# A change to a kernel

A Trainium2 kernel in raw Bass. Each change is traced through the code before it is run; then its result is given, and at the end why.

## The inputs

From the reference program:

~~~python
D_MODEL = 1024
BATCH = 1
SEQ = 1024
DEPTH = 1
CHUNK = 64
Q_BLOCK = 128
HEAD_DIM = 64
N_HEADS_A = 8
N_HEADS_B = 8
IDX_HEADS = 8
IDX_DIM = 64
TOPK_MAX = 256
ROPE_DIM = HEAD_DIM // 4
ROPE_THETA = 500000.0
N_GROUPS = 4
EXPERTS_PER_GROUP = 8
N_EXPERTS = N_GROUPS * EXPERTS_PER_GROUP
TOPK_IN_GROUP = 2
D_EXPERT = 512
EXPERT_BLOCK = 128
RMS_EPS = 1e-6
NEG_INF = -1e30
ATTN_SCALE = HEAD_DIM ** -0.5
IDX_SCALE = IDX_DIM ** -0.5
W_IN_SPLITS = (N_HEADS_A * HEAD_DIM, HEAD_DIM, HEAD_DIM, IDX_HEADS * IDX_DIM, IDX_DIM, IDX_HEADS,
               N_HEADS_B * HEAD_DIM, N_HEADS_B * HEAD_DIM, N_HEADS_B * HEAD_DIM, N_HEADS_B,
               D_MODEL, D_MODEL)
W_IN_COLS = sum(W_IN_SPLITS)
kernel_name = 'hybrid_dsa_fox_hiermoe_adaln_block'
_drawn_inputs = setup_inputs
def setup_inputs(seed: int = 0) -> dict:
    key = jax.random.key(seed)
    ks = jax.random.split(key, 24)
    L, D = DEPTH, D_MODEL
    def nrm(k, shape, scale):
        return jax.random.normal(k, shape, jnp.float32) * scale
    x = nrm(ks[0], (BATCH, SEQ, D), 1.0)
    c = nrm(ks[1], (BATCH, D), 1.0)
    start = jax.random.randint(ks[2], (BATCH, 1), 0, 64, dtype=jnp.int32) * CHUNK
    positions = (start + jnp.arange(SEQ, dtype=jnp.int32)[None, :]).astype(jnp.int32)
    return {
        'x': x,
        'c': c,
        'positions': positions,
        'w_mod': nrm(ks[3], (L, D, 6 * D), D ** -0.5),
        'b_mod': nrm(ks[4], (L, 6 * D), 0.02),
        'g_mix': 1.0 + nrm(ks[5], (L, D), 0.02),
        'w_in': nrm(ks[6], (L, D, W_IN_COLS), D ** -0.5),
        'b_forget': 2.0 + nrm(ks[7], (L, N_HEADS_B), 0.5),
        'w_out_a': nrm(ks[8], (L, N_HEADS_A * HEAD_DIM, D), (N_HEADS_A * HEAD_DIM) ** -0.5),
        'w_out_b': nrm(ks[9], (L, N_HEADS_B * HEAD_DIM, D), (N_HEADS_B * HEAD_DIM) ** -0.5),
        'w_out': nrm(ks[10], (L, D, D), D ** -0.5),
        'g_ffn': 1.0 + nrm(ks[11], (L, D), 0.02),
        'w_group': nrm(ks[12], (L, D, N_GROUPS), D ** -0.5),
        'b_group': nrm(ks[13], (L, N_GROUPS), 0.01),
        'w_router': nrm(ks[14], (L, D, N_EXPERTS), D ** -0.5),
        'b_router': nrm(ks[15], (L, N_EXPERTS), 0.01),
        'w_e_gate': nrm(ks[16], (L, N_EXPERTS, D, D_EXPERT), D ** -0.5),
        'w_e_up': nrm(ks[17], (L, N_EXPERTS, D, D_EXPERT), D ** -0.5),
        'w_e_down': nrm(ks[18], (L, N_EXPERTS, D_EXPERT, D), D_EXPERT ** -0.5),
        'g_final': 1.0 + nrm(ks[19], (D,), 0.02),
    }
def setup_inputs(seed=0):
    import zlib
    import numpy as np
    out = dict(_drawn_inputs(seed))
    spreads = {}
    factors = {'b_group': 6.754, 'b_router': 4.293, 'g_final': 2.839}
    for name, (base, spread) in spreads.items():
        noise = np.random.default_rng([zlib.crc32(name.encode()), seed]).standard_normal(out[name].shape)
        drawn = base * np.exp(spread * noise) if base else spread * noise
        out[name] = __import__('jax').numpy.asarray(drawn.astype(out[name].dtype))
    for name, factor in factors.items():
        out[name] = (out[name] * factor).astype(out[name].dtype)
    return out
~~~

## The kernel

This version passes the check below. Parts that the changes do not touch are left out, as marked.

~~~python
from contextlib import ExitStack
import numpy as np
import concourse.bass as bass
from concourse import mybir
F32 = mybir.dt.float32
F32R = mybir.dt.float32r
BF16 = mybir.dt.bfloat16
F16 = mybir.dt.float16
I32 = mybir.dt.int32
ALU = mybir.AluOpType
ACT = mybir.ActivationFunctionType
AX = mybir.AxisListType
ds = bass.ds
P = 128
D = 1024
S = 1024
KT = D // P
TT = S // P
HD = 64
NH = 8
PAIRS = NH // 2
# ... lines 22 to 26 left out
NG, EPG = 4, 8
NE = NG * EPG
# ... lines 29 to 38 left out
BLOCKS = (S * NSEL // TB + NE + AHEAD - 1) // AHEAD * AHEAD
# ... lines 40 to 42 left out
ORDER = [g * EPG + e for e in range(EPG) for g in range(NG)]
EPS = 1e-6
NEG = -1e30
U = 1024
# ... lines 47 to 55 left out
UNITS = [("b", p, b) for p in range(PAIRS) for b in range(TT - 1, -1, -1)]
UNITS += [("a", p, b) for p in range(PAIRS) for k in range(TT // 2) for b in (TT - 1 - k, k)]
N_B, N_U = PAIRS * TT, 2 * PAIRS * TT
# ... lines 59 to 61 left out
LAST_CHUNK = {k: c for c, (k, a) in enumerate(CHUNKS)}
# ... lines 63 to 68 left out
SPLIT_AT[N_U - TT + 3] = 6
# ... lines 70 to 82 left out
N_GATES = 4 + 2 * (KT - 1)
QA_BANKS = (6, 7, 4, 5, 0, 1, 2, 3)
MOD_ROWS = {(1, 0): (0, 1), (1, 1): (2, 3), (2, 0): (4, 5), (6, 0): (6, 7)}
CUM_AT, CUM_TURNED_AT = 2, 4
PT = 8
def key_groups(n):
    b = UNITS[n][2]
    return [range(k, min(k + 2, b + 1)) for k in range(0, b + 1, 2)]
# ... lines 91 to 96 stand in the diff
    def __init__(self, sem):
        self.sem, self.n, self.i, self.per, self.n0 = sem, 0, None, 0, 0
    def up(self, ins, by=1):
        ins.then_inc(self.sem, by)
        self.n += by
        return self.now()
    def now(self):
        return self.n if self.i is None else self.i * self.per + self.n
# ... lines 105 to 110 left out
def build(nc, x, c, positions, w_mod, b_mod, g_mix, w_in, b_forget, w_out_a, w_out_b, w_out, g_ffn,
# ... lines 112 to 121 left out
    mod_d = nc.dram_tensor("mod_rows", (4, D), F32).ap()
    with ExitStack() as ctx:
# ... lines 124 to 127 left out
        ident = sb("ident", [P, P])
        upper = sb("upper", [P, P])
        ones = sb("ones", [P, P])
        small = sb("small", [P, 600])
        with nc.sbuf_tensor("arena", [P, 51 * U], F32) as arena:
# ... lines 133 to 144 left out
        def at(u, n, shape=None):
            a = arena[:, int(u * U):int(u * U) + n]
            if shape is not None:
                names = " ".join(f"a{k}" for k in range(len(shape)))
                a = a.rearrange(f"p ({names}) -> p {names}", **{f"a{k}": s for k, s in enumerate(shape)})
            return a
        def fr(u, n, shape=None):
# ... lines 152 to 155 left out
            if shape is not None:
                names = " ".join(f"a{k}" for k in range(len(shape)))
                a = a.rearrange(f"p ({names}) -> p {names}", **{f"a{k}": s for k, s in enumerate(shape)})
            return a
        ps = ctx.enter_context(nc.psum_tensor("ps", [P, 8, 512], F32))
        used = [0]
        def sm(n, shape=None):
            a = small[:, used[0]:used[0] + n]
            used[0] += n
            if shape is not None:
                names = " ".join(f"a{k}" for k in range(len(shape)))
                a = a.rearrange(f"p ({names}) -> p {names}", **{f"a{k}": s for k, s in enumerate(shape)})
# ... lines 168 to 173 left out
        ssq = sm(TT)
        rstd = sm(TT)
        wi = sm(TT * NH, [TT, NH])
# ... lines 177 to 180 left out
        h_lo4, h_hi4 = ([fr(u + 4 * half, 4 * U, [4, KT, P]) for half in range(2)] for u in (0, 16))
# ... lines 182 to 207 left out
        late = used[0]
# ... lines 209 to 216 left out
        assert used[0] - late >= TT * (NG + NE)
# ... lines 218 to 235 left out
        lg = [[at(16 + 2 * k + z, U) for z in range(2)] for k in range(4)]
# ... lines 237 to 243 left out
        gt1, sh2, a2, gt2 = acc[2:6]
# ... lines 245 to 251 left out
        o_lo = [[[half_tile(o_at[g][kt] + half / 2) for kt in range(4)] for g in range(2)] for half in range(2)]
# ... lines 253 to 257 left out
        m_at = [(8, 8.5), (9, 9.5)] + [(37.5, 38.5), (39.5, 40.5)] * 3
        m_hi = [[half_tile(u).rearrange("p (k n) -> p k n", n=P) for u in us] for us in m_at]
        m_lo = [fr(16 + kt, U) for kt in range(KT)]
        x1 = [at(u, U) for u in (34, 35, 41, 28, 30, 31, 32, 33)]
        xf = [at(t, U) for t in range(TT)]
        ytmp = at(42, U)
        sqj = at(44, 512).bitcast(BF16)
# ... lines 265 to 271 stand in the diff
            a = at(doff[0] / U, n, shape)
            doff[0] += n
            return a
        gmx, kmin, pgr, v1, v2, ee = (dsp(TT) for _ in range(6))
        g12 = dsp(2 * TT, [2, TT])
        key4, oh4, ex4 = (dsp(TT * NG, [TT, NG]) for _ in range(3))
        ein, key8 = (dsp(TT * EPG, [TT, EPG]) for _ in range(2))
        oh8 = [dsp(TT * EPG, [TT, EPG]) for _ in range(2)]
        em = dsp(TT * NE, [TT, NE])
        ohe = [dsp(TT * NE, [TT, NE]) for _ in range(2)]
        mb, mx, later = (dsp((TT + 1) * NE // 2).bitcast(BF16).rearrange("q (e t) -> q e t", t=TT + 1) for _ in range(3))
        strict = dsp(P // 2).bitcast(BF16)
        oneb = dsp(P // 2).bitcast(BF16)
        nbi, nbf, pst, pend = (dsp(NE) for _ in range(4))
        i4, i8 = dsp(NG), dsp(EPG)
# ... lines 287 to 301 left out
        run_end, run_at, run_len = (upper[:, k * NE:(k + 1) * NE].bitcast(I32) for k in range(3))
        n_used = upper[:, 3 * NE:3 * NE + 1].bitcast(I32)
# ... lines 304 to 314 left out
        idx_g = [ones[:, 40 + q:41 + q].bitcast(I32) for q in range(AHEAD)]
        idx_s = [ones[:, 48 + 2 * q:50 + 2 * q].bitcast(I32) for q in range(AHEAD)]
# ... lines 317 to 332 left out
        mod_out = sem("mod_out")
# ... lines 334 to 342 left out
        x1_ok = sem("x1_ok")
        yt_ok = sem("yt_ok")
        h2_ok = sem("h2_ok")
        h2_out = [sem(f"h2_out{z}") for z in range(2)]
        h2t_ps = sem("h2t_ps")
        h2t_ok = sem("h2t_ok")
        r_in = sem("r_in")
        lg_ps = sem("lg_ps")
        lg_ok = sem("lg_ok")
# ... lines 352 to 387 left out
        lg_done = sem("lg_done")
# ... lines 389 to 404 left out
        dve_chain = sem("dve_chain")
# ... lines 406 to 410 left out
        ssq_ok = sem("ssq_ok")
        ms_ok = sem("ms_ok")
        sqrt_ok = sem("sqrt_ok")
# ... lines 414 to 440 left out
        def _(sp):
# ... lines 442 to 447 left out
            sp.dma_start(bfb, b_forget[0:1, :].to_broadcast([P, NH])).then_inc(p_in, 16)
            for k in range(4):
                sp.dma_start(mod1[k], w_mod_v[:, k % 2 * 4:k % 2 * 4 + 4, k // 2 * D:(k // 2 + 1) * D]).then_inc(mod_in[k], 16)
            for k in range(2):
                kts = slice(4 * k, 4 * k + 4)
                sp.dma_start(wcat[:, kts, 0:W_F], w_in_v[:, kts, C_KA:C_KA + W_F]).then_inc(wi_in[k], 16)
            sp.dma_start(wcat[:, :, W_F:W_N], w_in_v[:, :, C_F:C_F + NH], allow_slow_non_contiguous=True).then_inc(wi_in[1], 16)
            def slot_load(s):
                for j, col in enumerate(SLOT_COLS[s]):
# ... lines 457 to 473 left out
            def bias_rows(p):
                for z in range(2):
                    sp.dma_start(bias[p % 2][z], cum_d[2 * p + z:2 * p + z + 1, :].to_broadcast([P, S])).then_inc(row_in[p % 2], 16)
# ... lines 477 to 483 left out
            for s in GATE_SLOTS:
# ... lines 485 to 499 left out
                if s == 7:
                    sp.wait_ge(mrow_ok, 10)
                    sp.dma_start(mod_d.rearrange("(o j) d -> o (j d)", o=1), at(45, 4 * U)[0:1, :]).then_inc(mod_out, 16)
            for k, s in enumerate(QA_SLOTS):
                sp.wait_ge(qa_ps, TT * k + TT)
                slot_load(s + 2)
            for p, s in enumerate(QK_SLOTS):
                sp.wait_ge(raw_ps, 2 * p + 2)
                if s + 2 < SLOTS:
                    slot_load(s + 2)
            sp.wait_ge(v_ps, 5)
            bias_rows(1)
            for p in range(1, PAIRS - 1):
                sp.wait_ge(lg_done, 2 * TT * p)
                bias_rows(p + 1)
            sp.wait_ge(pv_done, GROUP_AT[N_B])
# ... lines 516 to 521 stand in the diff
                    sp.dma_start(w_raw[z][:, g * 512:(g + 1) * 512].rearrange("q (t n) -> q t n", t=4),
                                 w[0].rearrange("(t q) n -> q t n", q=P)[:, :, m * P:(m + 1) * P]).then_inc(wo_in[z], 16)
            def gates_back(u):
                m, half = u % KT, u // KT
                for g in range(2):
                    sp.dma_start(gates[u % 4][:, g, :], gate_d[g * KT + m][:, half * 512:half * 512 + 512]).then_inc(gate_in[u % 4], 16)
            def weights_out(n):
                for k in range(2):
                    kts = slice(4 * k, 4 * k + 4)
# ... lines 531 to 535 left out
            sp.wait_ge(lg_done, 2 * N_U)
# ... lines 537 to 549 left out
            for t in range(TT):
                if t == 4:
                    sp.wait_ge(mg_done, 2 + N_G)
                sp.dma_start(x1[t], x_v[t]).then_inc(x_in[t], 16)
            sp.dma_start(wgr[:, :, 0:NG], w_group[0].rearrange("(t q) n -> q t n", q=P), allow_slow_non_contiguous=True).then_inc(r_in, 16)
            sp.dma_start(wgr[:, :, NG:NG + NE], w_router[0].rearrange("(t q) n -> q t n", q=P), allow_slow_non_contiguous=True).then_inc(r_in, 16)
            sp.dma_start(bgr[:, 0:NG], b_group[0:1, :].to_broadcast([P, NG])).then_inc(r_in, 16)
            sp.dma_start(bgr[:, NG:NG + NE], b_router[0:1, :].to_broadcast([P, NE])).then_inc(r_in, 16)
# ... lines 558 to 568 left out
            for t in range(TT):
                sp.wait_ge(x1_ok, 2 * t + 2)
                sp.dma_start(y_d[t * P:(t + 1) * P, :], x1[t]).then_inc(x1_out, 16)
                sp.wait_ge(h2_ok, 2 * t + 2)
                sp.dma_start(h2_d[t * P:(t + 1) * P, :], h2[t % 2]).then_inc(h2_out[t % 2], 16)
            sp.wait_ge(x1_ok, 2 * TT)
            sp.dma_start(gfin, g_final.rearrange("(o n) -> o n", o=1).to_broadcast([P, D])).then_inc(gf_in, 16)
            sp.wait_ge(y_ps, 2 * TT)
# ... lines 577 to 582 stand in the diff
            weights_gu(2, 2)
            sp.wait_ge(table_ok, 2)
            weights_dn(2, 2)
            sp.wait_ge(used_ok, 1)
            def next_expert(c, e):
                free = sp.value_load(run_end[0:1, e - SETS:e - SETS + 1], min_val=1, max_val=BLOCKS)
                sp.wait_ge(gu_ps, free)
                weights_gu(c, e)
                sp.wait_ge(down_ps, free)
                weights_dn(c, e)
            for e in range(SETS, NE):
# ... lines 594 to 602 left out
        def _(pool):
            chain = Tally(pool_chain)
            def link(ins):
                pool.wait_ge(pool_chain, chain.up(ins))
# ... lines 607 to 610 left out
            pool.memset(ident[:], 0.0).then_inc(pool_chain, 1)
            pool.memset(upper[:], 1.0).then_inc(pool_chain, 1)
            pool.memset(ones[:], 1.0).then_inc(consts, 1)
            chain.n = 2
            pool.wait_ge(pool_chain, 2)
            pool.affine_select(out=ident[:], in_=ident[:], compare_op=ALU.not_equal, fill=1.0, base=0,
# ... lines 617 to 621 left out
            pool.wait_ge(ssq_ok, TT)
            pool.wait_ge(modp_ok, 1)
            pool.memset(at(45, 4 * U), 0.0).then_inc(consts, 1)
            for t in range(TT):
# ... lines 626 to 628 left out
                for j, col in enumerate((P_KI, P_KA)):
# ... lines 630 to 633 left out
                chain.up(pool.tensor_scalar(wi[:, t, :], kraw[t % 2][:, P_WI:P_WI + NH], float(np.float32(NH ** -0.5)), None, ALU.mult))
                pool.wait_ge(pool_chain, chain.now())
# ... lines 636 to 640 left out
            for n in range(N_B):
                _, p, b = UNITS[n]
                if n % TT == 0:
                    pool.wait_ge(row_in[p % 2], 32 * (p // 2 + 1))
                else:
                    pool.wait_ge(lg_done, 2 * n)
                for z in range(2):
                    diagonal = bias[p % 2][z][:, b * P:(b + 1) * P]
                    pool.affine_select(out=diagonal, in_=diagonal, compare_op=ALU.is_ge, fill=NEG, base=0,
# ... lines 650 to 655 stand in the diff
            chain.up(pool.memset(oneb, 1.0))
            link(pool.memset(later, 1.0))
            chain.up(pool.memset(later[:, :, 0:1], 0.0))
            chain.up(pool.iota(i4, [[1, NG]], base=0, channel_multiplier=0, allow_small_or_imprecise_dtypes=True))
            chain.up(pool.iota(i8, [[1, EPG]], base=0, channel_multiplier=0, allow_small_or_imprecise_dtypes=True))
            chain.up(pool.iota(ib, [[1, ROWS]], base=0, channel_multiplier=0, allow_small_or_imprecise_dtypes=True))
            chain.up(pool.iota(iq, [[0, NT], [1, TB]], base=0, channel_multiplier=0, allow_small_or_imprecise_dtypes=True))
# ... lines 663 to 666 left out
            for z in range(2):
                pool.wait_ge(h2_out[z], 16 * TT // 2)
# ... lines 669 to 704 left out
        def _(act):
            act.wait_ge(mrow_ps, 1)
            act.activation(sil, ps[:, 7, 16:16 + KT], ACT.Exp, scale=-1.0).then_inc(silu_e, 1)
            def square(t):
                act.wait_ge(x_in[t], 16)
                if t >= 2:
                    act.wait_ge(ssq_ok, t - 1)
                act.activation(sq_out[t % 2], xs[:, t, :], ACT.Square, accum_out=ssq[:, t:t + 1]).then_inc(ssq_ok, 1)
# ... lines 713 to 716 left out
            for t in range(TT):
                if t + 1 < TT:
                    square(t + 1)
                act.wait_ge(ms_ok, t + 1)
                act.activation(rstd[:, t:t + 1], ssq[:, t:t + 1], ACT.Sqrt).then_inc(sqrt_ok, 1)
# ... lines 722 to 724 left out
            for i, bank in enumerate((6, 4)):
# ... lines 726 to 729 left out
            for kt in (0, 3, 6):
                for half in range(2):
                    act.activation(hT4[half][:, :, kt, :], hT4[half][:, :, kt, :], ACT.Identity, bias=sh1[:, kt:kt + 1], scale=a1[:, kt:kt + 1]).then_inc(xt_act, 1)
            act.wait_ge(ang_ok, 1)
            act.activation(sin2[:, :, 0, :], angr, ACT.Sin).then_inc(sin_ok, 1)
            act.activation(cos2[:, :, 0, :], angr, ACT.Sin, scale=0.5).then_inc(sin_ok, 1)
# ... lines 736 to 762 left out
            def positive(c):
                k, a = CHUNKS[c]
                for z in range(2):
# ... lines 766 to 773 left out
                    act.activation(relu[n % 3][:, a:e], ps[:, CHUNK_BANKS[c % 3][z], 0:e - a], ACT.Relu, scale=float(HD ** -0.5)).then_inc(relu_ok, 1)
# ... lines 775 to 793 left out
            def qa_copy(q):
                act.wait_ge(qa_ps, q + 1)
                if q == 0:
                    act.wait_ge(mod_out, 16)
# ... lines 798 to 802 left out
            def raw_out(p, j):
                k = 2 * p + j
                act.wait_ge(raw_ps, k + 1)
                act.activation(raw[p][j], ps[:, 2 * (k % 2):2 * (k % 2) + 2, :].rearrange("p a n -> p (a n)"), ACT.Copy,
                               scale=float(HD ** -0.5) if j == 1 else 1.0).then_inc(raw_ok, 1)
# ... lines 808 to 812 left out
            def exps(n):
                b = UNITS[n][2]
                for z in range(2):
                    buf, u = lg[n % 4][z][:, 0:WB[b]], 2 * (n % TT) + z
                    act.wait_ge(lg_done, 2 * n + z + 1)
                    act.activation(buf, buf, ACT.Exp, bias=nmax[:, u:u + 1], scale=-1.0, accum_out=rs[:, u:u + 1]).then_inc(p_done, 1)
# ... lines 819 to 824 left out
            def high_o(j, half):
                g, kt = O_ORDER[j]
                if half == 0:
                    act.wait_ge(o_done, (kt + 1) * TT if g == 1 else N_B + (kt + 1) * TT)
                act.activation(o_hi[half][g][kt], oT[g][kt][:, half * 512:half * 512 + 512], ACT.Copy).then_inc(hhi_ok, 1)
# ... lines 830 to 842 left out
            act.activation(fl, fe, ACT.Exp, scale=-1.0).then_inc(f_exp, 1)
# ... lines 844 to 853 left out
            for k, s in enumerate(QA_SLOTS):
# ... lines 855 to 860 left out
            for p, s in enumerate(QK_SLOTS):
# ... lines 862 to 870 left out
            for n in range(-LEAD, N_U):
# ... lines 872 to 874 left out
                if n + LEAD < N_U:
# ... lines 876 to 898 left out
                    for kt in (2 * (u - KT - 3), 2 * (u - KT - 3) + 1):
                        high_out(kt, 0)
            act.wait_ge(yab_ps, N_G - 1)
            high_m(0)
            high_m(1)
            for kt in range(KT):
                high_out(kt, 1)
# ... lines 906 to 929 stand in the diff
            act.activation(ee, ee, ACT.Exp).then_inc(g_e, 1)
            act.wait_ge(used_ok, 1)
            used = act.value_load(n_used[0:1, :], min_val=1, max_val=BLOCKS)
            def xt_copy(b, read):
                act.wait_ge(rows_ps, b + 1)
                if read is not None:
                    act.wait_ge(gu_ps, read)
# ... lines 937 to 963 left out
            for t in range(TT):
                act.wait_ge(x_in[t], 48)
                if t >= 1:
                    act.wait_ge(ssq_ok, 2 * TT + t)
                act.activation(sqj, xf[t], ACT.Square, accum_out=ssq[:, t:t + 1]).then_inc(ssq_ok, 1)
                act.wait_ge(ms_ok, 2 * TT + t + 1)
                act.activation(rstd[:, t:t + 1], ssq[:, t:t + 1], ACT.Sqrt).then_inc(sqrt_ok, 1)
        @block.tensor
        def _(pe):
            pe.wait_ge(consts, 3)
            pe.wait_ge(c_in, 16)
            pe.transpose(ps[:, 7, 16:16 + KT], rows_c[0:KT, :], ident[0:KT, 0:KT]).then_inc(mrow_ps, 1)
            for t in range(TT):
                pe.wait_ge(xn_ok, t + 1)
                for h in range(2):
                    if t >= 3:
                        pe.wait_ge((xt_act, xt_dve)[h], t - 2)
                    for j in range(4):
                        kt = 4 * h + j
                        m = pe.transpose(ps[:, (2 * t + h) % 6, j * P:(j + 1) * P], xs[:, t, kt * P:(kt + 1) * P], ident[:])
                    m.then_inc(xt_ps, 1)
            pe.wait_ge(sil_ok, 2)
            pe.transpose(ps[:, 7, 32:56], rows_bg[0:24, :], ident[0:24, 0:24])
            pe.transpose(ps[:, 7, 56:56 + TT], rows_f[0:TT, :], ident[0:TT, 0:TT]).then_inc(mrow_ps, 1)
            for i, bank in enumerate((6, 4)):
# ... lines 989 to 995 left out
                for h in range(2):
                    pe.wait_ge((acc_ok, mrow_ok)[h], i + 1)
                    for k in range(8 * i + 4 * (1 - h), 8 * i + 4 * (1 - h) + 4):
                        if h == 0:
                            m = pe.matmul(ps[:, 7, k:k + 1], acc[i][:, (k % KT) * P:(k % KT + 1) * P], ones[:, 0:1], start=True, stop=True)
                        else:
                            m = pe.matmul(ps[:, 7, k:k + 1], mrow[i][0:1, k % 4 * P:(k % 4 + 1) * P], ones[0:1, 0:1], start=True, stop=True)
# ... lines 1003 to 1019 left out
            def turn(t):
# ... lines 1021 to 1026 left out
                for j in range(4):
                    pe.transpose(ps[:, 4 + t % 2, j * P:(j + 1) * P], q[:, j * P:(j + 1) * P], ident[:])
                for j in range(2):
                    m = pe.transpose(ps[:, 6 + t % 2, j * P:(j + 1) * P], ktm[t % 2][:, j, :], ident[:])
                m.then_inc(it_ps, 1)
            def index_scores(c):
# ... lines 1033 to 1042 left out
                for z in range(2):
                    half = slice(z * HD, (z + 1) * HD)
                    pe.matmul(ps[:, CHUNK_BANKS[c % 3][z], 0:e - a], qiT[half, pair, blk * P:(blk + 1) * P],
                              kT[half, 0, a:e], start=True, stop=True).then_inc(rel_ps, 1)
# ... lines 1047 to 1058 left out
            def by_tokens(s, j, kt, bank, half):
                cols = slice(kt * P, (kt + 1) * P)
                return three_products(ps[:, bank, :].rearrange("p (t n) -> p t n", t=4), slot_hi(s, j)[:, cols], slot_lo(s, j)[:, cols],
                                      h_hi4[half][:, :, kt, :], h_lo4[half][:, :, kt, :], kt == 0, kt == KT - 1)
# ... lines 1063 to 1068 left out
            def piece(g, kt):
                j, half = g // 2, g % 2
                if kt == 0:
                    pe.wait_ge(slot_rest, j + 1)
                    pe.wait_ge(h_rest, 4 * half + 4)
# ... lines 1074 to 1077 left out
                m = by_tokens(0, j, kt, 6 + g % 2, half)
# ... lines 1079 to 1086 left out
            def running_gates():
# ... lines 1088 to 1090 left out
                pe.matmul(ps[:, 6, 0:TT * NH], ones[:], fx.rearrange("p a b -> p (a b)"), start=False, stop=True).then_inc(cum_ps, 1)
            def running_gates_turned():
                pe.wait_ge(cum_sb, 1)
                for t in range(TT):
                    m = pe.transpose(ps[0:NH, 6 + t // 4, (t % 4) * P:(t % 4 + 1) * P], cum[:, t, :], ident[:])
                m.then_inc(cum_ps, 1)
            def gate(m, j):
# ... lines 1098 to 1101 left out
                for kt in range(KT):
                    for half in range(2):
                        x = by_tokens(m, j, kt, 2 * (k % 3) + half, half)
                x.then_inc(gate_ps, 1)
            def mod_row(n):
# ... lines 1107 to 1113 left out
                pe.matmul(ps[0:1, 6 + n % 2, :], ones[:, 0:1], acc[2 + n // 2][:, n % 2 * 512:n % 2 * 512 + 512], start=True, stop=True).then_inc(mrow_ps, 1)
# ... lines 1115 to 1125 left out
            def qa_turn(r):
# ... lines 1127 to 1129 left out
                for j in range(2):
                    for i in range(2):
                        m = pe.transpose(ps[:, 4 + r % 2, (2 * j + i) * P:(2 * j + i + 1) * P],
                                         atm[2 * r + i].rearrange("p h d -> p (h d)")[:, j * P:(j + 1) * P], ident[:])
                m.then_inc(qat_ps, 1)
            def raw_tile(p, j):
# ... lines 1136 to 1141 left out
                for kt in range(KT):
                    for half in range(2):
                        m = by_tokens(KT + 2 + p, j, kt, 2 * (k % 2) + half, half)
# ... lines 1145 to 1156 left out
            def scores(n):
                kind, p, b = UNITS[n]
                if kind == "b":
                    q, k = raw[p]
                    if n == 0:
                        pe.wait_ge(raw_ok, 2 * PAIRS)
                else:
# ... lines 1164 to 1175 stand in the diff
                if f == 0:
                    pe.wait_ge(n_done, 2 * n + 2)
                if k == 0:
                    pe.wait_ge(v_ok, 8)
                if k >= 3:
                    pe.wait_ge(pt_copied, k - 2)
                for i, kb in enumerate(keys):
                    for z in range(2):
                        m = pe.transpose(ps[:, turn_bank(k), (2 * i + z) * P:(2 * i + z + 1) * P], lg[n % 4][z][:, kb * P:(kb + 1) * P], ident[:])
                m.then_inc(t_done, 1)
            def values(n, f):
                kind, p, b = UNITS[n]
# ... lines 1188 to 1191 left out
                for i, kb in enumerate(keys):
# ... lines 1193 to 1215 left out
            for n in range(-LEAD, N_U + 1):
                groups = len(key_groups(n)) if 0 <= n < N_U else 0
                for f in range(min(groups, 3)):
                    turn_p(n, f)
                if n + LEAD < N_U:
# ... lines 1221 to 1228 left out
            pe.wait_ge(o_done, N_U)
            for u in range(N_G):
                half, z, bank = u // KT, u % 4, 2 * (u % 4)
                pe.wait_ge(mg_done, max(2, u - 1))
                pe.wait_ge(wlo_ok, u + 1)
                for g in (1, 0):
                    pe.wait_ge(hlo_ok, SPLIT_DONE * (half + 1) - (4 if g == 1 and half == 0 else 0))
                    for kt in range(4):
                        rows = slice(g * 512 + kt * P, g * 512 + (kt + 1) * P)
                        m = three_products(ps[:, bank + g, :], w_hi[z][:, rows], w_lo[z][:, rows],
                                           o_hi[half][g][kt], o_lo[half][g][kt], kt == 0, kt == 3)
# ... lines 1240 to 1263 stand in the diff
                    if r >= 2:
                        pe.wait_ge(yt_ok, 2 * (r - 2) + n + 1)
                    pe.wait_ge(hlo_ok, max(WOUT_DONE[n], M_DONE[r]))
                    rows = slice(r * P, (r + 1) * P)
                    for kt in range(KT):
                        m = three_products(ps[:, 2 * (r % 2) + n, :], m_hi[r][kt // 4][:, kt % 4, :], m_lo[kt][:, rows],
                                           wout_hi[n][kt], wout_lo[n][kt], kt == 0, kt == KT - 1)
# ... lines 1271 to 1279 left out
            ranks = ps[:, 0, 0:TT * NE].rearrange("q (e t) -> q e t", t=TT)
            pe.matmul(ranks, strict, mb[:, :, 1:TT + 1], start=True, stop=False)
            pe.matmul(ranks, oneb, mx[:, :, 0:TT], start=False, stop=True)
            pe.matmul(ps[:, 1, 0:NE], oneb, mx[:, :, TT], start=True, stop=True).then_inc(rank_ps, 1)
# ... lines 1284 to 1294 left out
            def rows_turned(b):
                pe.wait_ge(xg_ok, b + 1)
                rows_t = xrow.rearrange("r (p t) -> r t p", t=NX)
                for t in range(NX):
                    m = pe.transpose(ps[:, 0, t * P:(t + 1) * P], rows_t[:, t, :], ident[:])
# ... lines 1300 to 1307 left out
            def hidden_turned(b):
                pe.wait_ge(hid_ok, b + 1)
                hid_t = hid.rearrange("r (p t) -> r t p", t=NH_T)
                for t in range(NH_T):
                    m = pe.transpose(ps[:, 4, t * P:(t + 1) * P], hid_t[:, t, :], ident[:])
# ... lines 1313 to 1358 left out
            with pe.Fori(0, (NE - 2) // SETS) as i:
# ... lines 1360 to 1362 left out
            last = NE - 1
# ... lines 1364 to 1368 left out
        def _(dve):
            chain = Tally(dve_chain)
            def link(ins):
                dve.wait_ge(dve_chain, chain.up(ins))
# ... lines 1373 to 1399 left out
            def mean(t):
                dve.wait_ge(ssq_ok, t + 1)
                dve.tensor_scalar(ssq[:, t:t + 1], ssq[:, t:t + 1], 1.0 / D, EPS, ALU.mult, ALU.add).then_inc(ms_ok, 1)
# ... lines 1403 to 1408 left out
            for t in range(TT):
                if t + 1 < TT:
                    mean(t + 1)
                dve.wait_ge(sqrt_ok, t + 1)
                link(dve.reciprocal(rstd[:, t:t + 1], rstd[:, t:t + 1]))
                dve.tensor_scalar(xs[:, t, :], xs[:, t, :], rstd[:, t:t + 1], None, ALU.mult).then_inc(xn_ok, 1)
# ... lines 1415 to 1431 left out
            for kt in range(KT):
                if kt % 3:
                    for half in range(2):
                        dve.tensor_scalar(hT4[half][:, :, kt, :], hT4[half][:, :, kt, :], a1[:, kt:kt + 1], sh1[:, kt:kt + 1], ALU.mult, ALU.add).then_inc(xt_dve, 1)
# ... lines 1436 to 1438 left out
            dve.wait_ge(dve_chain, chain.now())
# ... lines 1440 to 1462 left out
            for t in range(TT):
# ... lines 1464 to 1469 left out
                cs = cos2[:, t].rearrange("p a b -> p (a b)").unsqueeze(1)
                sn = sin2[:, t].rearrange("p a b -> p (a b)").unsqueeze(1)
                chain.up(dve.tensor_tensor(tq[:, 0], q, cs.to_broadcast([P, NH, ROPE]), ALU.mult))
                chain.up(dve.tensor_tensor(tq[:, 1], q, sn.to_broadcast([P, NH, ROPE]), ALU.mult))
                chain.up(dve.tensor_tensor(tk[:, 0], k, cs.to_broadcast([P, 2, ROPE]), ALU.mult))
                link(dve.tensor_tensor(tk[:, 1], k, sn.to_broadcast([P, 2, ROPE]), ALU.mult))
# ... lines 1476 to 1509 left out
            for n in range(N_IU):
# ... lines 1511 to 1514 left out
                if h == 0:
                    dve.tensor_scalar(s_blk, relu[n % 3][:, 0:w], wi[:, blk, h:h + 1], None, ALU.mult).then_inc(score_ok, 1)
                else:
                    dve.wait_ge(score_ok, n)
                    dve.scalar_tensor_tensor(s_blk, relu[n % 3][:, 0:w], wi[:, blk, h:h + 1], s_blk, ALU.mult, ALU.add).then_inc(score_ok, 1)
# ... lines 1520 to 1528 left out
            dve.wait_ge(dve_chain, chain.now())
            scb = [sc[:, MOFF[b]:MOFF[b] + WB[b]] for b in range(B0, TT)]
            def count_block(op, thr, b):
                if b >= 2:
                    dve.wait_ge(dve_chain, chain.now() - 1)
                chain.up(dve.tensor_scalar(junk[b % 2][:, 0:WB[B0 + b]], scb[b], thr(b), None, op, ALU.add,
                                           accum_out=cnt[:, b:b + 1]))
            def count(op, thr):
                for b in range(NSB):
                    count_block(op, thr, b)
                dve.wait_ge(dve_chain, chain.now())
# ... lines 1540 to 1553 left out
            def bit_set():
                link(dve.tensor_tensor(cand.bitcast(I32), thr_bits.bitcast(I32), bitt.bitcast(I32).to_broadcast([P, NSB]), ALU.bitwise_or))
# ... lines 1556 to 1558 left out
            def bit_keep():
                dve.wait_ge(dve_chain, chain.now())
# ... lines 1561 to 1563 left out
            def largest(n):
                kind, p, b = UNITS[n]
                w = WB[b]
                dve.wait_ge(qk_done, n + 1)
                if n >= 4:
                    dve.wait_ge(t_done, GROUP_AT[n - 3])
                else:
                    dve.wait_ge(v_ps, n + 5)
                for z in range(2):
                    u = 2 * (n % TT) + z
                    if kind == "b":
                        added = bias[p % 2][z][:, 0:w]
# ... lines 1576 to 1582 stand in the diff
                u = 2 * (n % TT)
                dve.wait_ge(p_done, 2 * n + 2)
                dve.reciprocal(rinv[:, u:u + 2], rs[:, u:u + 2]).then_inc(r_ok, 1)
            def scaled(n):
                b = UNITS[n][2]
                dve.wait_ge(r_ok, n + 1)
                for z in range(2):
                    buf, u = lg[n % 4][z][:, 0:WB[b]], 2 * (n % TT) + z
                    dve.tensor_scalar(buf, buf, rinv[:, u:u + 1], None, ALU.mult).then_inc(n_done, 1)
            def out(n):
                kind, p, b = UNITS[n]
# ... lines 1594 to 1596 left out
            def signs_back():
# ... lines 1598 to 1600 left out
                dve.wait_ge(dve_chain, chain.now())
# ... lines 1602 to 1611 left out
            def rope_a(q):
# ... lines 1613 to 1615 left out
                cs = cos2[:, t].rearrange("p a b -> p (a b)").unsqueeze(1)
                sn = sin2[:, t].rearrange("p a b -> p (a b)").unsqueeze(1)
                chain.up(dve.tensor_tensor(tq[:, 0], part_q, cs.to_broadcast([P, 4, ROPE]), ALU.mult))
                link(dve.tensor_tensor(tq[:, 1], part_q, sn.to_broadcast([P, 4, ROPE]), ALU.mult))
# ... lines 1620 to 1627 left out
            for s in range(1, SLOTS):
                at_room += room[s]
                while k < len(steps) and (at_cost + steps[k][0] / 2) * sum(room.values()) <= at_room * sum(c for c, _ in steps):
                    at_cost += steps[k][0]
                    parts[s].append(steps[k][1])
                    k += 1
            assert k == len(steps)
            for s in range(1, SLOTS):
# ... lines 1636 to 1649 left out
                    for j in range(2):
                        low_slot(s + 1, j)
                if s == KT + 1:
                    for q in range(TT):
                        rope_a(q)
                if KT + 2 <= s < KT + 4:
                    for q in range(TT + 4 * (s - KT - 2), TT + 4 * (s - KT - 2) + 4):
                        rope_a(q)
# ... lines 1658 to 1664 stand in the diff
                g, kt = O_ORDER[j]
                dve.wait_ge(hhi_ok, split.n + 1)
                split.up(dve.tensor_tensor(o_lo[half][g][kt], oT[g][kt][:, half * 512:half * 512 + 512], o_hi[half][g][kt].bitcast(F32), ALU.subtract))
            def low_w(u):
                dve.wait_ge(whi_ok, u + 1)
                dve.tensor_tensor(w_lo[u % 4], w_raw[u % 4], w_hi[u % 4].bitcast(F32), ALU.subtract).then_inc(wlo_ok, 1)
            for n in range(-LEAD, N_U + 2):
                if n >= 2:
                    out(n - 2)
                if n + LEAD < N_U:
                    largest(n + LEAD)
                if 0 <= n + LEAD - 1 < N_U:
# ... lines 1677 to 1684 left out
            dve.wait_ge(dve_chain, chain.now())
# ... lines 1686 to 1689 left out
            def low_m(t):
                rows = slice(t * P, (t + 1) * P)
# ... lines 1692 to 1696 left out
            for u in range(N_G):
# ... lines 1698 to 1709 left out
                    chain.up(dve.tensor_tensor(e[:, g, :], e[:, g, :], ps[:, bank + g, :], ALU.mult))
                dve.wait_ge(dve_chain, chain.now())
                dve.tensor_tensor(mT[:, u % KT, u // KT * 512:u // KT * 512 + 512], e[:, 0, :], e[:, 1, :], ALU.add).then_inc(mg_done, 1)
            low_m(0)
            low_m(1)
            for kt in range(KT):
                low_out(kt, 1)
# ... lines 1717 to 1725 stand in the diff
                    dve.wait_ge(y_ps, Y_ORDER.index((t, n)) + 1)
                    if t >= 1:
                        dve.wait_ge(x1_ok, 2 * (t - 1) + n + 1)
                    dve.tensor_tensor(ytmp[:, cols], ps[:, 2 * (t % 2) + n, :], gt1[:, cols], ALU.mult).then_inc(yt_ok, 1)
                    if n == 0:
                        dve.wait_ge(x_in[t], 32)
                    dve.wait_ge(yt_ok, 2 * t + n + 1)
# ... lines 1733 to 1757 stand in the diff
                link(dve.tensor_tensor(key, vals, top.unsqueeze(2).to_broadcast([P, TT, n]), ALU.is_equal))
                link(dve.scalar_tensor_tensor(key, key, -2.0 * n, iota.unsqueeze(1).to_broadcast([P, TT, n]), ALU.mult, ALU.add))
                link(dve.tensor_reduce(kmin, key, AX.X, ALU.min))
                link(dve.tensor_tensor(onehot, key, kmin.unsqueeze(2).to_broadcast([P, TT, n]), ALU.is_equal))
            for k in range(NT):
                chain.up(dve.memset(part[k * TB:(k + 1) * TB, :], float(k - NT)))
            chain.up(dve.memset(mb[:, :, 0:1], 0.0))
            first_of_max(grp, NG, gmx, key4, i4, oh4)
            dve.tensor_tensor(ex4, grp, gmx.unsqueeze(2).to_broadcast([P, TT, NG]), ALU.subtract).then_inc(g_sub, 1)
            em4 = em.rearrange("q t (e g) -> q t g e", g=NG)
            link(dve.tensor_tensor(em4, exl.rearrange("q t (g e) -> q t g e", g=NG),
                                   oh4.unsqueeze(3).to_broadcast([P, TT, NG, EPG]), ALU.mult))
            link(dve.tensor_reduce(ein, em.rearrange("q t (e g) -> q t e g", g=NG), AX.X, ALU.add))
# ... lines 1771 to 1774 left out
            for k in range(2):
                chain.up(dve.tensor_tensor(ohe[k].rearrange("q t (e g) -> q t g e", g=NG), oh4.unsqueeze(3).to_broadcast([P, TT, NG, EPG]),
                                           oh8[k].unsqueeze(2).to_broadcast([P, TT, NG, EPG]), ALU.mult))
            dve.wait_ge(dve_chain, chain.now())
# ... lines 1779 to 1782 left out
            link(dve.tensor_reduce(pgr, ex4, AX.X, ALU.add))
# ... lines 1784 to 1789 left out
            link(dve.tensor_scalar(nbi.bitcast(I32), ps[:, 1, 0:NE], float(TB - 1), None, ALU.add))
# ... lines 1791 to 1796 left out
            link(dve.tensor_tensor(em, ps[:, 0, 0:TT * NE].rearrange("q (e t) -> q t e", t=TT), pst.unsqueeze(1).to_broadcast([P, TT, NE]), ALU.add))
            for k in range(2):
                chain.up(dve.tensor_tensor(ohe[k], ohe[k], em, ALU.mult))
            dve.wait_ge(dve_chain, chain.now())
            for k in range(2):
                chain.up(dve.tensor_reduce(dstf[:, k, :], ohe[k], AX.X, ALU.add))
            dve.wait_ge(dve_chain, chain.now())
# ... lines 1804 to 1806 left out
            def one_hot(out, iota, index, n, items):
                return dve.tensor_tensor(out, iota.unsqueeze(1).to_broadcast([P, items, n]),
                                         index.unsqueeze(2).to_broadcast([P, items, n]), ALU.is_equal)
            def over_blocks(out, what):
                return dve.tensor_tensor(out, owned, what.unsqueeze(2).to_broadcast([P, 2 * TT, ROWS]), ALU.mult)
            link(one_hot(owned, ib, slot_b, ROWS, 2 * TT))
            chain.up(over_blocks(named, tokf.rearrange("q k t -> q (k t)")))
            for k in range(2):
                half = slice(k * TT, (k + 1) * TT)
                m = one_hot(in_slot[:, half, :], iq, slot_q[:, half], P, TT)
# ... lines 1817 to 1823 left out
            link(dve.tensor_copy(n_used, pend[:, NE - 1:NE]))
# ... lines 1825 to 1840 left out
            dve.wait_ge(dve_chain, chain.now())
# ... lines 1842 to 1875 left out
            for t in range(TT):
                dve.wait_ge(ssq_ok, 2 * TT + t + 1)
                dve.tensor_scalar(ssq[:, t:t + 1], ssq[:, t:t + 1], 1.0 / D, EPS, ALU.mult, ALU.add).then_inc(ms_ok, 1)
                dve.wait_ge(sqrt_ok, 2 * TT + t + 1)
                dve.reciprocal(rstd[:, t:t + 1], rstd[:, t:t + 1]).then_inc(yt_ok, 1)
                dve.wait_ge(yt_ok, 2 * TT + t + 1)
                dve.scalar_tensor_tensor(xf[t], xf[t], rstd[:, t:t + 1], gfin, ALU.mult, ALU.mult).then_inc(f_ok, 1)
_INS = ['x', 'c', 'positions', 'w_mod', 'b_mod', 'g_mix', 'w_in', 'b_forget', 'w_out_a', 'w_out_b', 'w_out', 'g_ffn',
        'w_group', 'b_group', 'w_router', 'b_router', 'w_e_gate', 'w_e_up', 'w_e_down', 'g_final']
_OUTS = [((1, S, D), 'float32')]
def kernel(**inputs):
# ... lines 1887 to 1892 left out
    for name in _INS:
        a = _np.ascontiguousarray(inputs[name])
        arrays[f"in_{name}_dram"] = a
        args.append(nc.dram_tensor(f"in_{name}_dram", a.shape, _mybir.dt.from_np(a.dtype), kind="ExternalInput").ap())
    for i, (shape, dtype) in enumerate(_OUTS):
        dt = _mybir.dt.from_np(_np.dtype(dtype))
        args.append(nc.dram_tensor(f"out_{i}_dram", shape, dt, kind="ExternalOutput").ap())
# ... lines 1900 to 1903 left out
~~~

## The check

Each version is built for the chip and then run in the instruction-level simulator with its race detector on. The run must end, and the outputs must be finite and agree with the reference within bounds. A version can fail by a data race, a semaphore race, a deadlock, NaN or inf, wrong values, a read of memory that it has not written, or a refusal by the build. The simulator fills memory that was never written with NaN and refuses most reads of bytes that still belong to an earlier tile. The race detector takes semaphore waits and drains, with what follows from them, as order. Queue order serves between TensorE's matmuls and transposes, except in the row-tile case below; on another engine it does not order a compute instruction's write after an earlier compute instruction's read, whatever the distance. It also counts as data races, when nothing orders them, two engines on one PSUM bank and 32-partition quadrant, reads included; two matmuls from different row tiles of one tiling mode into one bank and quadrant; and two Pool instructions in which different Q7 cores both read or both write the same 16 partitions, the cores being counted from each operand's start partition. A wait on an engine's compute instruction covers its earlier compute instructions. Most reads of SBUF or PSUM bytes last written under another tensor's name are refused, padding included.

## Change 1, to the kernel above

~~~diff
--- before.py
+++ after.py
@@ -91,6 +91,9 @@
 GROUP_AT = [0]
 for _n in range(N_U):
     GROUP_AT.append(GROUP_AT[-1] + len(key_groups(_n)))
+SCORE_SET = [0]
+for _n in range(1, N_U):
+    SCORE_SET.append(1 - SCORE_SET[-1] if max(UNITS[_n][2], UNITS[_n - 1][2]) < 4 else 0)
 def turn_bank(k):
     return (7, 4, 5)[k % 3]
 class Tally:
@@ -265,7 +268,10 @@
         h2 = [at(49 + z, U) for z in range(2)]
         h2T = [[at(u, 512) for u in us] for us in ((24.5, 25.5), (43, 43.5))]
         wgr = at(44.5, KT * (NG + NE), [KT, NG + NE])
-        bgr = ones[:, 0:NG + NE]
+        bgr = small[:, late + TT * (NG + NE):late + (TT + 1) * (NG + NE)]
+        spent = wi.rearrange("p t h -> p (t h)")
+        sums_r = spent[:, 0:NG + NE]
+        cols_m = spent[:, NG + NE:NG + NE + 3 * KT].rearrange("p (r k) -> p r k", r=3)
         lgt = small[:, late:late + TT * (NG + NE)].rearrange("p (t e) -> p t e", t=TT)
         doff = [26 * U]
         def dsp(n, shape=None):
@@ -516,6 +522,8 @@
             for j in range(4):
                 sp.dma_start(acc[2 + j], mod_d[j:j + 1, :].to_broadcast([P, D])).then_inc(mod_out, 16)
             sp.dma_start(gffn, g_ffn[0:1, :].to_broadcast([P, D])).then_inc(mod_out, 16)
+            for j, row in enumerate((mod_d[1:2, :], mod_d[2:3, :], g_ffn[0:1, :])):
+                sp.dma_start(cols_m[:, j, :], row.rearrange("o (t p) -> p (o t)", p=P), allow_slow_non_contiguous=True).then_inc(mod_out, 16)
             def weights_o(u):
                 m, z = u % KT, u % 4
                 for g, w in enumerate((w_out_a, w_out_b)):
@@ -577,6 +585,8 @@
             weights_gu(0, 0, ((1, 1),))
             sp.wait_ge(x1_out, 16 * TT)
             sp.wait_ge(ssq_ok, 2 * TT)
+            sp.wait_ge(h2t_ps, 2 * TT)
+            sp.wait_ge(h2_ok, 2 * TT)
             weights_dn(0, 0)
             weights_gu(1, 1)
             weights_dn(1, 1)
@@ -650,6 +660,7 @@
                                        pattern=[[-1, P]], channel_multiplier=1).then_inc(mask_ok, 1)
             pool.wait_ge(yab_ps, N_G)
             pool.wait_ge(x1_ok, 2 * TT)
+            pool.wait_ge(h2t_ps, 2 * TT)
             pool.wait_ge(ssq_ok, 2 * TT)
             pool.wait_ge(x1_out, 16 * TT)
             chain.up(pool.memset(strict, 1.0))
@@ -906,24 +917,27 @@
             act.wait_ge(yab_ps, N_G)
             high_m(2)
             high_m(3)
+            def squares(t):
+                act.wait_ge(x1_ok, 2 * t + 2)
+                if t >= 1:
+                    act.wait_ge(ssq_ok, TT + t)
+                act.activation(sqj, x1[t], ACT.Square, accum_out=ssq[:, t:t + 1]).then_inc(ssq_ok, 1)
+                act.wait_ge(ms_ok, TT + t + 1)
+                act.activation(rstd[:, t:t + 1], ssq[:, t:t + 1], ACT.Sqrt).then_inc(sqrt_ok, 1)
             for t in range(TT + 1):
                 if 2 <= t < TT - 2:
                     act.wait_ge(y_ps, 2 * t + 2)
                     high_m(t + 2)
-                if t < TT:
-                    act.wait_ge(x1_ok, 2 * t + 2)
-                    if t >= 1:
-                        act.wait_ge(ssq_ok, TT + t)
-                    act.activation(sqj, x1[t], ACT.Square, accum_out=ssq[:, t:t + 1]).then_inc(ssq_ok, 1)
-                    act.wait_ge(ms_ok, TT + t + 1)
-                    act.activation(rstd[:, t:t + 1], ssq[:, t:t + 1], ACT.Sqrt).then_inc(sqrt_ok, 1)
+                if t < TT - 1:
+                    squares(t)
                 if t >= 1:
                     u = t - 1
                     for h in range(2):
                         act.wait_ge(h2t_ps, 2 * u + h + 1)
                         if u >= 2:
-                            act.wait_ge(lg_ps, u - 1)
+                            act.wait_ge(lg_ps, u)
                         act.activation(h2T[u % 2][h], ps[:, 4 + h, :], ACT.Copy).then_inc(h2t_ok, 1)
+            squares(TT - 1)
             act.wait_ge(g_sub, 1)
             act.activation(ex4, ex4, ACT.Exp).then_inc(g_e, 1)
             act.wait_ge(g_sub, 2)
@@ -1164,12 +1178,12 @@
                     q, k = qaT[p // 2][:, p % 2, :], kT[:, 1, :]
                     if n == N_B:
                         pe.wait_ge(qat_ok, TT)
-                pe.wait_ge(lg_done, 2 * n)
+                pe.wait_ge(lg_done, 2 * n - 2 if n and SCORE_SET[n] != SCORE_SET[n - 1] and b < 4 and UNITS[n - 1][2] < 4 else 2 * n)
                 for a in range(0, WB[b], 512):
                     e = min(a + 512, WB[b])
                     for z in range(2):
                         half = slice(z * HD, (z + 1) * HD)
-                        m = pe.matmul(ps[:, 2 * z + a // 512, 0:e - a], q[half, b * P:(b + 1) * P], k[half, a:e], start=True, stop=True)
+                        m = pe.matmul(ps[:, 2 * z + a // 512 + SCORE_SET[n], 0:e - a], q[half, b * P:(b + 1) * P], k[half, a:e], start=True, stop=True)
                 m.then_inc(qk_done, 1)
             def turn_p(n, f):
                 k, keys = GROUP_AT[n] + f, key_groups(n)[f]
@@ -1240,24 +1254,24 @@
                 m.then_inc(yab_ps, 1)
             def h2_turned(u):
                 for h in range(2):
-                    pe.wait_ge(h2_ok, 2 * u + h + 1)
+                    pe.wait_ge(x1_ok, 2 * u + h + 1)
                     if u >= 1:
                         pe.wait_ge(h2t_ok, 2 * u - 1 + h)
                     for j in range(4):
                         kt = 4 * h + j
-                        m = pe.transpose(ps[:, 4 + h, j * P:(j + 1) * P], h2[u % 2][:, kt * P:(kt + 1) * P], ident[:])
+                        m = pe.transpose(ps[:, 4 + h, j * P:(j + 1) * P], x1[u][:, kt * P:(kt + 1) * P], ident[:])
                     m.then_inc(h2t_ps, 1)
             def router_logits(u):
-                if u == 0:
-                    pe.wait_ge(r_in, 64)
-                if u >= 2:
-                    pe.wait_ge(lg_ok, u - 1)
+                pe.wait_ge(lg_ok, max(2, u + 1))
                 for kt in range(KT):
                     if kt % 4 == 0:
                         pe.wait_ge(h2t_ok, 2 * u + kt // 4 + 1)
                     m = pe.matmul(ps[:, 6 + u % 2, 0:NG + NE], h2T[u % 2][kt // 4][:, kt % 4 * P:(kt % 4 + 1) * P], wgr[:, kt, :], start=kt == 0, stop=kt == KT - 1)
                 m.then_inc(lg_ps, 1)
             for t in range(TT + 2):
+                if t == 1:
+                    pe.wait_ge(lg_ok, 1)
+                    pe.matmul(ps[:, 6, 0:NG + NE], ones[:], sums_r, start=True, stop=True).then_inc(lg_ps, 1)
                 for r, n in Y_GROUPS.get(t, ()):
                     if (r, n) in ((0, 0), (1, 0)):
                         pe.wait_ge(mg_done, 2 + N_G - 3 + r)
@@ -1576,7 +1590,7 @@
                         dve.wait_ge(mask_ok, 2 * n + z + 1)
                     else:
                         added = sc[:, MOFF[b]:MOFF[b] + w]
-                    dve.tensor_tensor_reduce(lg[n % 4][z][:, 0:w], ps[:, 2 * z:2 * z + 2, :].rearrange("p a n -> p (a n)")[:, 0:w],
+                    dve.tensor_tensor_reduce(lg[n % 4][z][:, 0:w], ps[:, 2 * z + SCORE_SET[n]:2 * z + 2, :].rearrange("p a n -> p (a n)")[:, 0:w],
                                              added, -1.0 if kind == "b" else -root, 3e38, ALU.add, ALU.min,
                                              nmax[:, u:u + 1]).then_inc(lg_done, 1)
             def inverse(n):
@@ -1658,7 +1672,7 @@
                 for step in parts[s][early:]:
                     step()
             def modulate_a2():
-                dve.wait_ge(mod_out, 96)
+                dve.wait_ge(mod_out, 144)
                 chain.up(dve.scalar_tensor_tensor(a2, a2, 1.0, gffn, ALU.add, ALU.mult))
             split = Tally(hlo_ok)
             def low_o(j, half):
@@ -1717,9 +1731,18 @@
             low_m(2)
             low_m(3)
             dve.wait_ge(r_in, 64)
+            router_t = lgt.rearrange("p t e -> p (t e)")[:, 0:KT * (NG + NE)].rearrange("p (t e) -> p t e", t=KT)
+            shift, scale, gain = (cols_m[:, j, :] for j in range(3))
+            chain.up(dve.tensor_tensor(router_t, wgr, shift.unsqueeze(2).to_broadcast([P, KT, NG + NE]), ALU.mult))
+            link(dve.scalar_tensor_tensor(scale, scale, 1.0, gain, ALU.add, ALU.mult))
+            dve.tensor_reduce(sums_r, router_t.rearrange("p t e -> p e t"), AX.X, ALU.add).then_inc(lg_ok, 1)
+            dve.wait_ge(lg_ps, 1)
+            chain.up(dve.tensor_tensor(bgr, bgr, ps[:, 6, 0:NG + NE], ALU.add))
+            dve.wait_ge(dve_chain, chain.now())
+            dve.tensor_tensor(wgr, wgr, scale.unsqueeze(2).to_broadcast([P, KT, NG + NE]), ALU.mult).then_inc(lg_ok, 1)
             def route_in(u):
-                dve.wait_ge(lg_ps, u + 1)
-                dve.tensor_tensor(lgt[:, u, :], ps[:, 6 + u % 2, 0:NG + NE], bgr, ALU.add).then_inc(lg_ok, 1)
+                dve.wait_ge(lg_ps, u + 2)
+                dve.scalar_tensor_tensor(lgt[:, u, :], ps[:, 6 + u % 2, 0:NG + NE], rstd[:, u:u + 1], bgr, ALU.mult, ALU.add).then_inc(lg_ok, 1)
             for t in range(TT):
                 for n in range(2):
                     cols = slice(n * 512, (n + 1) * 512)
@@ -1733,25 +1756,23 @@
                     dve.tensor_tensor(x1[t][:, cols], x1[t][:, cols], ytmp[:, cols], ALU.add).then_inc(x1_ok, 1)
                 if 2 <= t < TT - 2:
                     low_m(t + 2)
+                if t >= 2:
+                    dve.wait_ge(h2_out[t % 2], 16 * (t // 2))
+                halves = (slice(0, 512), slice(512, 1024))
+                for h in halves:
+                    chain.up(dve.tensor_tensor(h2[t % 2][:, h], x1[t][:, h], a2[:, h], ALU.mult))
                 dve.wait_ge(ssq_ok, TT + t + 1)
                 dve.tensor_scalar(ssq[:, t:t + 1], ssq[:, t:t + 1], 1.0 / D, EPS, ALU.mult, ALU.add).then_inc(ms_ok, 1)
                 dve.wait_ge(sqrt_ok, TT + t + 1)
                 link(dve.reciprocal(rstd[:, t:t + 1], rstd[:, t:t + 1]))
-                if t >= 2:
-                    dve.wait_ge(h2_out[t % 2], 16 * (t // 2))
-                    dve.wait_ge(h2t_ps, 2 * (t - 1))
-                halves = (slice(0, 512), slice(512, 1024))
                 for h in halves:
-                    chain.up(dve.scalar_tensor_tensor(h2[t % 2][:, h], x1[t][:, h], rstd[:, t:t + 1], a2[:, h], ALU.mult, ALU.mult))
-                for k, h in enumerate(halves):
-                    dve.wait_ge(dve_chain, chain.now() - 1 + k)
-                    dve.tensor_tensor(h2[t % 2][:, h], h2[t % 2][:, h], sh2[:, h], ALU.add).then_inc(h2_ok, 1)
+                    dve.scalar_tensor_tensor(h2[t % 2][:, h], h2[t % 2][:, h], rstd[:, t:t + 1], sh2[:, h], ALU.mult, ALU.add).then_inc(h2_ok, 1)
                 if t >= 2:
                     route_in(t - 2)
             route_in(TT - 2)
             route_in(TT - 1)
             dve.wait_ge(dc_ok, 1)
-            dve.wait_ge(lg_ok, TT)
+            dve.wait_ge(lg_ok, TT + 2)
             grp, exl = lgt[:, :, 0:NG], lgt[:, :, NG:NG + NE]
             def first_of_max(vals, n, top, key, iota, onehot):
                 link(dve.tensor_reduce(top, vals, AX.X, ALU.max))
~~~

### Trace

1. Hunks in order.
- SCORE_SET: per-unit bank offset 0 or 1.
- `bgr` moves from `ones[:, 0:36]` to `small[late+288:late+324]`. `sums_r` (36 columns) and `cols_m` (24) lie over `wi` (64 columns).
- SP: three column DMAs, `mod_out` +48.
- SP and Pool: extra waits on `h2t_ps`, `h2_ok`.
- ACT: `squares(t)`; `squares(7)` goes after the loop; the `lg_ps` wait changes from u-1 to u.
- PE scores: wait value and bank offset change.
- PE: transposes read `x1`, not `h2`; a ones-matmul into bank 6; new `lg_ok` values.
- DVE `largest`: reads from the offset bank.
- DVE: `modulate_a2` waits 144; the router fold is added; `route_in` multiplies by `rstd`.
- DVE: the `h2` product is moved ahead of the `ssq_ok` wait; the final `lg_ok` wait is TT+2.

2. SCORE_SET by hand. "b" units run b = 7,6,5,4,3,2,1,0. At b=3 the previous b is 4, so 0; then b=2 gives 1, b=1 gives 0, b=0 gives 1; the next b=7 gives 0. "a" units run 7,0,6,1,5,2,4,3, and each neighbouring pair holds a b of 4 or more, so all are 0. Unit b=2 (n=5) waits `lg_done` 8, so unit 3 (b=4, banks 0-3) has been read, while unit 4 may still be read from banks 0 and 2. Unit 5 writes banks 1 and 3. Unit 6 (b=1) waits 10, so unit 4 is done, and writes 0 and 2. Could two row tiles meet in one bank? z=0 keeps to banks 0,1 and z=1 to 2,3. The DVE slice `2 * z + SCORE_SET[n]:2 * z + 2` holds w ≤ 512 at offset 1. Banks agree.

3. `cols_m`: 36+24=60 ≤ 64. `wi` is read by DVE in the `N_IU` loop, before `largest` in its stream. SP writes after `sp.wait_ge(pv_done, GROUP_AT[N_B])`, which follows `lg_done`, so the printed reads are covered. Increments: 16 for the store, 64 for the rows, 16 for `gffn`, 48 new, total 144, matching `dve.wait_ge(mod_out, 144)`. Rows 1 and 2 are `sh2` and the raw `a2`, since `gt1, sh2, a2, gt2 = acc[2:6]`.

4. `bgr` at late+288: does it fit, and is it dead space? The value of `late` and lines 209-216 are left out; the assert gives only 288. No printed line shows a conflict. Its DMA comes after `sp.wait_ge(mg_done, 2 + N_G)`, past attention. `ones` is no longer overwritten before the ones-matmul; `idx_g` and `idx_s` belong to routing afterwards.

5. Router fold. Algebra: (x1·rstd·a2 + sh2)W + b = rstd·x1(a2W) + sh2·W + b. `router_t` is issued, then `link` on `scale` waits for both. The reduce gives `lg_ok` 1. PE at t==1 waits for that and sets `lg_ps` 1. DVE adds into `bgr`, waits the chain, scales `wgr`, and sets `lg_ok` 2. The read of `wgr` precedes its overwrite by the link. `ones[:]` as stationary operand sums `sums_r` over partitions and broadcasts the sum. Only one PSUM input is given to each DVE instruction. These operands are legal.

6. Counts. `lg_ok` after `route_in(u)` is u+3. `router_logits(2)` reuses bank 6 and waits 3, which is `route_in(0)`; u=7 waits 8, which is `route_in(5)`. `lg_ps` after logits u is u+2. ACT before copy u=2 waits 2, logits(0); u=7 waits 7, logits(5). The final 10 is TT+2. All agree.

7. Deadlock at the start? DVE blocks on `lg_ps` 1 before its x1 loop. PE must finish its t=0 work; whether that includes a row r≥2 or a transpose rests on `Y_GROUPS` and calls left out. Printed `Y_GROUPS` handling singles out (0,0) and (1,0), needing only `mg_done` and split values that DVE has already produced. No cycle is shown.

8. Deadlock at the end? ACT at t=8 copies u=7 and needs `h2t_ps` 16, hence `x1_ok` 16, which DVE raises before waiting `ssq_ok` 16. It needs `lg_ps` 7, hence `lg_ok` 6 from `route_in(3)`, issued in DVE trip 5. `squares(7)` then runs. No cycle.

9. Removed `dve.wait_ge(h2t_ps, 2 * (t - 1))`: PE now reads `x1`, so outside DVE `h2` is read only by its DMA, covered by `h2_out`. Overlays over `x1` gain `h2t_ps` waits in Pool and SP. DVE routing begins after `lg_ps` 9, which follows the transposes. These are closed.

10. Moved `h2` product. The old first read of `x1[t]` on DVE came after `dve.wait_ge(ssq_ok, TT + t + 1)`; ACT had waited `x1_ok` 2t+2, so the adds were complete. The new order at t=0:
- n=0: `ytmp`, wait `yt_ok` 1, add to `x1[0][:, 0:512]` (`x1_ok` 1).
- n=1: `ytmp`, wait `yt_ok` 2, add to `x1[0][:, 512:1024]` (`x1_ok` 2).
- no low_m, and no `h2_out` wait since t<2.
- product half 0 reads `x1[0][:, 0:512]`; product half 1 reads `x1[0][:, 512:1024]`.
Is half 0 ordered? The `yt_ok` 2 wait is met by an instruction after the n=0 add, and a wait covers earlier ones. Yes.

11. Is half 1 ordered? Its producer is the n=1 add. After it come no `x1_ok` wait, no chain wait and no drain before the half-1 product; `chain.up` does not wait. The `ssq_ok` wait that would order it is now behind the read. One DVE instruction, the half-0 product, stands between. The Trainium skill's VectorE page says DRAIN does not make a same-engine read-after-write safe. It also says one intervening DVE op removed the stale read in measurement; that is an observed effect, not one of the waits or drains that the check counts as order. So this pair is unordered on every schedule at t=0 and t=1, and again at 6 and 7, where t≥2 adds only `h2_out[t % 2]`, raised by an older trip's DMA.

12. The later multiply-add on `h2` follows `link(dve.reciprocal(...))`, whose chain value covers both products. `rstd` is covered too.

13. Weighing. Bank alternation, counts, aliases and the fold all hold on the printed lines. The fault met first is the DVE write of `x1[0][:, 512:1024]` and the unwaited DVE read of it by the moved product. Residual doubt: the detector might accept a read-after-write with an instruction between. The forecast is a data race.

Verdict before the run: it fails with a data race (chance of passing: 32 in 100).

### Result

The version failed with a data race.

~~~text
RaceCondition: Single-core race (core 0)
READ(arena) without proper synchronization with prior op WRITE(arena) which is DVE instruction #1422, but this READ is only synchronized with DVE instructions through #1421.
Prior Instruction I-12347 : DVE TensorTensor wait:S[yt_ok]>=2 out=[dt.float32@arena_set+35328:[[52224, 128], [1, 512]]] in=[dt.float32@arena_set+35328:[[52224, 128], [1, 512]], dt.float32@arena_set+43520:[[52224, 128], [1, 512]]] op=AluOpType.add  update:S[x1_ok]++1
Current Instruction I-12349 : DVE TensorTensor out=[dt.float32@arena_set+50688:[[52224, 128], [1, 512]]] in=[dt.float32@arena_set+35328:[[52224, 128], [1, 512]], dt.float32@arena_set+48640:[[52224, 128], [1, 512]]] op=AluOpType.mult  update:S[dve_chain]++1
~~~

## Trying a fix

Step 11 found it. The prior instruction, `x1_ok` add #1422 after `yt_ok` 2, writes the n=1 half of `x1[0]`; the current half-1 product reads it, synchronized only through #1421. Waiting for `x1_ok` 2t+2 before the products supplies the missing order every trip.

~~~diff
--- before.py
+++ after.py
@@ -1759,4 +1759,5 @@
                 if t >= 2:
                     dve.wait_ge(h2_out[t % 2], 16 * (t // 2))
+                dve.wait_ge(x1_ok, 2 * t + 2)
                 halves = (slice(0, 512), slice(512, 1024))
                 for h in halves:
~~~

The new wait is met by the trip's own second add, already issued earlier in the same stream, so it covers both halves, changes no count and cannot deadlock. The products stay ahead of the `ssq_ok` wait, as the change intended. What remains is a second fault hidden by the first one: the place of `bgr` past `late` and the omitted uses of `wi` rest on left-out lines. The printed counts and bank waits recount correctly, so a pass is likely. Chance of passing: 82 in 100.

The patched version passed the check.

The run confirms that the added wait closes the race and that nothing else in the change fails the check; the patched version was not run on a chip. It cures the fault. One wait for 2t+2 stands before both products, so it also holds the half-0 product for the n=1 add, whose output that product does not read. The half-0 product is already ordered through the `yt_ok` wait, so the same wait placed in front of the half-1 product alone would order the reported pair.

## Why change 1 failed

The deciding rule, in the check and the message, is that a VectorE read of what VectorE wrote needs a semaphore wait or a drain that covers the write; only between TensorE instructions does queue order serve, and not between two matmuls from different row tiles of one tiling mode into one bank and quadrant. The Trainium skill's VectorE page agrees that the automatic DRAIN is no such fence; it measured that one intervening DVE op removes the stale read, so the chip is likely unharmed here, without a guarantee. Before the change, the `ssq_ok` wait protected the read: the ACT square had waited `x1_ok` 2t+2.

The trace in hindsight. Steps 10 and 11 decided it: half 0 is covered through the `yt_ok` 2 wait, half 1 by nothing. Recounted: 16+64+16+48 = 144 on `mod_out`; `lg_ok` u+3 and `lg_ps` u+2; `lg_done` waits 8 and 10 for units 5 and 6; 36+24 = 60 of 64 columns. The result settles the doubt of step 13: the detector does not accept an intervening instruction as order. Step 4 (room and dead space for `bgr`) and step 7 (`Y_GROUPS`) rested on left-out lines, and step 3 partly so. The patched version passes with those parts unchanged, so the check finds no fault in them.

To carry over. When a read on an engine other than TensorE is moved ahead of a cross-engine wait, check whether that wait also ordered the read after the same engine's own last write. Ask this for each half separately, since the wait that covers the first half may stop one instruction short of the second.
